# Pairing decode-batch matmuls in the sample indexer and in the attention tail

A Trainium2 kernel in Tile, reviewed for correctness before it was run.

## The reference

~~~python
import jax, jax.numpy as jnp
from jax import lax
import numpy as np
D_MODEL = 1024
BATCH = 1
SEQ = 1024
DEPTH = 2
DEC_BATCH = 8
DEC_SEQ = 8
PAST_LEN = 1024
PAGE_SIZE = 128
N_META = 16
EPS = 1e-6
MASK_NEG = -1e30
A_WIDTH = D_MODEL // 2
A_HEAD = 128
A_HEADS = A_WIDTH // A_HEAD
A_CHUNK = 64
B_WIDTH = D_MODEL // 2
CONV_W = 31
C_HEADS = 8
C_HEAD_DIM = 64
C_WIDTH = C_HEADS * C_HEAD_DIM
C_KV_HEADS = 2
C_KV_WIDTH = C_KV_HEADS * C_HEAD_DIM
IDX_HEADS = 4
IDX_DIM = 64
TOPK_MAX = 256
Q_BLOCK = 128
ROPE_THETA = 500000.0
ROT_DIM = C_HEAD_DIM // 4
IDX_SCALE = (IDX_HEADS * IDX_DIM) ** -0.5
IN_SIZES = (A_WIDTH, A_WIDTH, A_WIDTH, A_WIDTH, 2 * B_WIDTH, B_WIDTH, C_WIDTH, C_KV_WIDTH, C_KV_WIDTH, IDX_HEADS * IDX_DIM, IDX_DIM, IDX_HEADS, C_WIDTH, 3 * D_MODEL)
N_IN = sum(IN_SIZES)
F32 = jnp.float32
kernel_name = 'hybrid_hgrn2_conformer_dsa_step'
def rmsnorm(x, g):
    xf = x.astype(F32)
    y = xf * lax.rsqrt(jnp.mean(xf * xf, axis=-1, keepdims=True) + EPS)
    return (y * g.astype(F32)).astype(x.dtype)
def layernorm(x, g, b):
    xf = x.astype(F32)
    mu = jnp.mean(xf, axis=-1, keepdims=True)
    d = xf - mu
    var = jnp.mean(d * d, axis=-1, keepdims=True)
    return (d * lax.rsqrt(var + EPS) * g.astype(F32) + b.astype(F32)).astype(x.dtype)
def rope(x, pos):
    half = ROT_DIM // 2
    inv = ROPE_THETA ** (-jnp.arange(half, dtype=F32) * 2.0 / ROT_DIM)
    ang = pos.astype(F32)[:, None] * inv
    cos = jnp.cos(ang)[:, None, :]
    sin = jnp.sin(ang)[:, None, :]
    xf = x.astype(F32)
    x1 = xf[..., :half]
    x2 = xf[..., half:ROT_DIM]
    out = jnp.concatenate([x1 * cos - x2 * sin, x2 * cos + x1 * sin, xf[..., ROT_DIM:]], axis=-1)
    return out.astype(x.dtype)
def project(h, norm_g, w_in, b_in):
    u = rmsnorm(h, norm_g) @ w_in + b_in
    parts, start = [], 0
    for n in IN_SIZES:
        parts.append(u[..., start:start + n])
        start += n
    return parts
def hgrn_inputs(aq, af, ai, lb):
    shp = aq.shape[:-1] + (A_HEADS, A_HEAD)
    f = af.astype(F32)
    lb = lb.astype(F32)
    logf = jnp.log(lb + (1.0 - lb) * jax.nn.sigmoid(f))
    k = (1.0 - lb) * jax.nn.sigmoid(-f)
    q = jax.nn.silu(aq.astype(F32))
    return q.reshape(shp), k.reshape(shp), ai.astype(F32).reshape(shp), logf.reshape(shp)
def gla_chunk(S, q, k, v, logf):
    c = q.shape[1]
    b = jnp.cumsum(logf, axis=1)
    o_inter = jnp.einsum('bthk,bhkv->bthv', q * jnp.exp(b), S)
    causal = jnp.tril(jnp.ones((c, c), dtype=bool))[None, :, :, None, None]
    diff = b[:, :, None] - b[:, None, :]
    dec = jnp.exp(jnp.where(causal, diff, MASK_NEG))
    att = jnp.einsum('bthk,btshk,bshk->bths', q, dec, k)
    o_intra = jnp.einsum('bths,bshv->bthv', att, v)
    blast = b[:, -1]
    k_dec = k * jnp.exp(blast[:, None] - b)
    S_new = jnp.exp(blast)[..., None] * S + jnp.einsum('bchk,bchv->bhkv', k_dec, v)
    return S_new, o_inter + o_intra
def hgrn_prompt(q, k, v, logf):
    nb = q.shape[0]
    S0 = jnp.zeros((nb, A_HEADS, A_HEAD, A_HEAD), F32)
    S1, o_meta = gla_chunk(S0, q[:, :N_META], k[:, :N_META], v[:, :N_META], logf[:, :N_META])
    def to_chunks(a):
        a = a[:, N_META:]
        n = a.shape[1] // A_CHUNK
        return a.reshape((nb, n, A_CHUNK) + a.shape[2:]).swapaxes(0, 1)
    def step(S, xs):
        return gla_chunk(S, *xs)
    S_fin, o = lax.scan(step, S1, (to_chunks(q), to_chunks(k), to_chunks(v), to_chunks(logf)))
    o = o.swapaxes(0, 1).reshape(nb, -1, A_HEADS, A_HEAD)
    return jnp.concatenate([o_meta, o], axis=1), S_fin
def conformer_conv(glu_in, z, buf, conv_w, conv_b, ln_g, ln_b, conv_pw, w_pb):
    a, g = jnp.split(glu_in, 2, axis=-1)
    u = a * jax.nn.sigmoid(g)
    xp = jnp.concatenate([buf.astype(u.dtype), u], axis=1)
    y = lax.conv_general_dilated(xp, conv_w[:, None, :].astype(xp.dtype), window_strides=(1,), padding='VALID', dimension_numbers=('NWC', 'WIO', 'NWC'), feature_group_count=B_WIDTH) + conv_b
    y = jax.nn.silu(layernorm(y, ln_g, ln_b))
    out = ((y @ conv_pw) * jax.nn.silu(z)) @ w_pb
    return out, xp[:, xp.shape[1] - (CONV_W - 1):]
def index_scores(qi, wi, ki):
    s = jnp.einsum('bqhd,bsd->bqhs', qi.astype(F32), ki.astype(F32))
    return jnp.einsum('bqhs,bqh->bqs', jax.nn.relu(s), wi.astype(F32) * IDX_SCALE)
def select_keys(scores, allowed, n_sel):
    scores = jnp.where(allowed, scores, MASK_NEG)
    val, idx = lax.top_k(scores, n_sel)
    return idx, val > 0.5 * MASK_NEG
def gather_rows(x, idx):
    return jax.vmap(lambda xb, ib: xb[ib])(x, idx)
def sparse_attend(q, kg, vg, valid):
    nb, nq = q.shape[:2]
    qg = q.reshape(nb, nq, C_KV_HEADS, C_HEADS // C_KV_HEADS, C_HEAD_DIM).astype(F32)
    logits = jnp.einsum('bqhgd,bqnhd->bqhgn', qg, kg.astype(F32)) * (C_HEAD_DIM ** -0.5)
    logits = jnp.where(valid[:, :, None, None, :], logits, MASK_NEG)
    p = jax.nn.softmax(logits, axis=-1)
    o = jnp.einsum('bqhgn,bqnhd->bqhgd', p, vg.astype(F32))
    return o.reshape(nb, nq, C_WIDTH).astype(q.dtype)
def dsa_prompt(q, k, v, qi, ki, wi):
    nb, nt = q.shape[:2]
    n_sel = min(TOPK_MAX, nt // 4)
    n_blk = -(-nt // Q_BLOCK)
    tp = n_blk * Q_BLOCK
    def pad(a):
        return jnp.pad(a, [(0, 0), (0, tp - nt)] + [(0, 0)] * (a.ndim - 2))
    qP, qiP, wiP = pad(q), pad(qi), pad(wi)
    key_pos = jnp.arange(nt)
    def block(i):
        start = i * Q_BLOCK
        qb = lax.dynamic_slice_in_dim(qP, start, Q_BLOCK, axis=1)
        qib = lax.dynamic_slice_in_dim(qiP, start, Q_BLOCK, axis=1)
        wib = lax.dynamic_slice_in_dim(wiP, start, Q_BLOCK, axis=1)
        qpos = start + jnp.arange(Q_BLOCK)
        sc = index_scores(qib, wib, ki)
        idx, valid = select_keys(sc, key_pos[None, :] <= qpos[:, None], n_sel)
        return sparse_attend(qb, gather_rows(k, idx), gather_rows(v, idx), valid)
    out = lax.map(block, jnp.arange(n_blk))
    return out.transpose(1, 0, 2, 3).reshape(nb, tp, C_WIDTH)[:, :nt]
def dsa_sample(q, k_new, v_new, qi, ki_new, wi, cache_k, cache_v, cache_kidx, page_table):
    nb, ns = q.shape[:2]
    past = page_table.shape[1] * PAGE_SIZE
    n_keys = past + ns
    n_sel = min(TOPK_MAX, n_keys // 4)
    ki_past = cache_kidx[page_table].reshape(nb, past, IDX_DIM)
    ki_all = jnp.concatenate([ki_past.astype(ki_new.dtype), ki_new], axis=1)
    sc = index_scores(qi, wi, ki_all)
    allowed = jnp.arange(n_keys)[None, :] <= (past + jnp.arange(ns))[:, None]
    idx, valid = select_keys(sc, allowed, n_sel)
    is_past = idx < past
    pidx = jnp.minimum(idx, past - 1)
    phys = jax.vmap(lambda pt, ii: pt[ii])(page_table, pidx // PAGE_SIZE) * PAGE_SIZE + pidx % PAGE_SIZE
    nidx = jnp.clip(idx - past, 0, ns - 1)
    def fetch(pool, new):
        flat = pool.reshape((-1,) + pool.shape[2:])
        return jnp.where(is_past[..., None, None], flat[phys].astype(new.dtype), gather_rows(new, nidx))
    return sparse_attend(q, fetch(cache_k, k_new), fetch(cache_v, v_new), valid)
def layer_forward(h, pos, lw, past):
    (norm_g, w_in, b_in, lb, gn_g, conv_w, conv_b, ln_g, ln_b, conv_pw, w_pa, w_pb, w_pc, w_out) = lw
    (aq, af, ai, az, b_glu, bz, cq, ck, cv, cqi, cki, cw, cz, gate) = project(h, norm_g, w_in, b_in)
    nb, nt = h.shape[:2]
    qa, ka, va, logf = hgrn_inputs(aq, af, ai, lb)
    if past is None:
        oa, s_new = hgrn_prompt(qa, ka, va, logf)
        buf = jnp.zeros((nb, CONV_W - 1, B_WIDTH), h.dtype)
    else:
        cache_k, cache_v, cache_kidx, s_old, buf, page_table = past
        s_new, oa = gla_chunk(s_old.astype(F32), qa, ka, va, logf)
        s_new = s_new.astype(s_old.dtype)
    ya = (rmsnorm(oa, gn_g).reshape(nb, nt, A_WIDTH).astype(h.dtype) * jax.nn.silu(az)) @ w_pa
    yb, buf_new = conformer_conv(b_glu, bz, buf, conv_w, conv_b, ln_g, ln_b, conv_pw, w_pb)
    qc = rope(cq.reshape(nb, nt, C_HEADS, C_HEAD_DIM), pos)
    kc = rope(ck.reshape(nb, nt, C_KV_HEADS, C_HEAD_DIM), pos)
    vc = cv.reshape(nb, nt, C_KV_HEADS, C_HEAD_DIM)
    qi = rope(cqi.reshape(nb, nt, IDX_HEADS, IDX_DIM), pos)
    ki = rope(cki[:, :, None, :], pos)[:, :, 0]
    if past is None:
        oc = dsa_prompt(qc, kc, vc, qi, ki, cw)
    else:
        oc = dsa_sample(qc, kc, vc, qi, ki, cw, cache_k, cache_v, cache_kidx, page_table)
    yc = (oc * jax.nn.silu(cz)) @ w_pc
    ga, gb, gc = jnp.split(jax.nn.sigmoid(gate), 3, axis=-1)
    h = h + (ga * ya + gb * yb + gc * yc) @ w_out
    return h, (kc, vc, ki, s_new, buf_new)
def setup_inputs(seed: int = 0) -> dict:
    key = jax.random.key(seed)
    ks = jax.random.split(key, 32)
    n_pages = PAST_LEN // PAGE_SIZE
    used = DEC_BATCH * n_pages
    n_phys = used + max(1, used // 4)
    nrm = jax.random.normal
    page_table = jax.random.permutation(ks[0], n_phys)[:used].reshape(DEC_BATCH, n_pages).astype(jnp.int32)
    return {
        'x_prompt': nrm(ks[1], (BATCH, SEQ, D_MODEL), F32),
        'x_sample': nrm(ks[2], (DEC_BATCH, DEC_SEQ, D_MODEL), F32),
        'cache_k': nrm(ks[3], (DEPTH, n_phys, PAGE_SIZE, C_KV_HEADS, C_HEAD_DIM), F32),
        'cache_v': nrm(ks[4], (DEPTH, n_phys, PAGE_SIZE, C_KV_HEADS, C_HEAD_DIM), F32),
        'cache_kidx': nrm(ks[5], (DEPTH, n_phys, PAGE_SIZE, IDX_DIM), F32),
        'state_hgrn': 0.5 * nrm(ks[6], (DEPTH, DEC_BATCH, A_HEADS, A_HEAD, A_HEAD), F32),
        'state_conv': 0.5 * nrm(ks[7], (DEPTH, DEC_BATCH, CONV_W - 1, B_WIDTH), F32),
        'page_table': page_table,
        'meta_tokens': nrm(ks[8], (N_META, D_MODEL), F32),
        'norm_g': 1.0 + 0.05 * nrm(ks[9], (DEPTH, D_MODEL), F32),
        'w_in': nrm(ks[10], (DEPTH, D_MODEL, N_IN), F32) * D_MODEL ** -0.5,
        'b_in': 0.01 * nrm(ks[11], (DEPTH, N_IN), F32),
        'lb_logits': 0.5 * nrm(ks[12], (DEPTH, A_WIDTH), F32),
        'hgrn_norm_g': 1.0 + 0.05 * nrm(ks[13], (DEPTH, A_HEAD), F32),
        'conv_w': nrm(ks[14], (DEPTH, CONV_W, B_WIDTH), F32) * CONV_W ** -0.5,
        'conv_b': 0.01 * nrm(ks[15], (DEPTH, B_WIDTH), F32),
        'conv_ln_g': 1.0 + 0.05 * nrm(ks[16], (DEPTH, B_WIDTH), F32),
        'conv_ln_b': 0.01 * nrm(ks[17], (DEPTH, B_WIDTH), F32),
        'conv_pw': nrm(ks[18], (DEPTH, B_WIDTH, B_WIDTH), F32) * B_WIDTH ** -0.5,
        'w_pa': nrm(ks[19], (DEPTH, A_WIDTH, D_MODEL), F32) * A_WIDTH ** -0.5,
        'w_pb': nrm(ks[20], (DEPTH, B_WIDTH, D_MODEL), F32) * B_WIDTH ** -0.5,
        'w_pc': nrm(ks[21], (DEPTH, C_WIDTH, D_MODEL), F32) * C_WIDTH ** -0.5,
        'w_out': nrm(ks[22], (DEPTH, D_MODEL, D_MODEL), F32) * D_MODEL ** -0.5,
        'final_norm_g': 1.0 + 0.05 * nrm(ks[23], (D_MODEL,), F32),
    }
def reference(x_prompt, x_sample, cache_k, cache_v, cache_kidx, state_hgrn, state_conv, page_table, meta_tokens, norm_g, w_in, b_in, lb_logits, hgrn_norm_g, conv_w, conv_b, conv_ln_g, conv_ln_b, conv_pw, w_pa, w_pb, w_pc, w_out, final_norm_g):
    sm = jax.nn.softmax(lb_logits.astype(F32), axis=0)
    lb_all = jnp.cumsum(sm, axis=0) - sm[0]
    nbp = x_prompt.shape[0]
    meta = jnp.broadcast_to(meta_tokens[None].astype(x_prompt.dtype), (nbp, N_META, x_prompt.shape[2]))
    hp = jnp.concatenate([meta, x_prompt], axis=1)
    pos_p = jnp.arange(hp.shape[1])
    past = page_table.shape[1] * PAGE_SIZE
    pos_s = past + jnp.arange(x_sample.shape[1])
    hs = x_sample
    pk, pv, pki, ps, pc = [], [], [], [], []
    sk, sv, ski, ss, sc = [], [], [], [], []
    for l in range(DEPTH):
        lw = (norm_g[l], w_in[l], b_in[l], lb_all[l], hgrn_norm_g[l], conv_w[l], conv_b[l], conv_ln_g[l], conv_ln_b[l], conv_pw[l], w_pa[l], w_pb[l], w_pc[l], w_out[l])
        hp, (k1, v1, ki1, s1, c1) = layer_forward(hp, pos_p, lw, None)
        hs, (k2, v2, ki2, s2, c2) = layer_forward(hs, pos_s, lw, (cache_k[l], cache_v[l], cache_kidx[l], state_hgrn[l], state_conv[l], page_table))
        pk.append(k1); pv.append(v1); pki.append(ki1); ps.append(s1); pc.append(c1)
        sk.append(k2); sv.append(v2); ski.append(ki2); ss.append(s2); sc.append(c2)
    y_prompt = rmsnorm(hp, final_norm_g)[:, N_META:]
    y_sample = rmsnorm(hs, final_norm_g)
    return (y_prompt, y_sample, jnp.stack(pk), jnp.stack(pv), jnp.stack(pki), jnp.stack(ps), jnp.stack(pc), jnp.stack(sk), jnp.stack(sv), jnp.stack(ski), jnp.stack(ss), jnp.stack(sc))
_drawn_inputs = setup_inputs
def setup_inputs(seed=0):
    import zlib
    import numpy as np
    out = dict(_drawn_inputs(seed))
    spreads = {}
    factors = {'b_in': 2.905,
     'conv_b': 8.0,
     'conv_ln_g': 3.577,
     'conv_ln_b': 22.724,
     'hgrn_norm_g': 2.991}
    for name, (base, spread) in spreads.items():
        noise = np.random.default_rng([zlib.crc32(name.encode()), seed]).standard_normal(out[name].shape)
        drawn = base * np.exp(spread * noise) if base else spread * noise
        out[name] = __import__('jax').numpy.asarray(drawn.astype(out[name].dtype))
    for name, factor in factors.items():
        out[name] = (out[name] * factor).astype(out[name].dtype)
    return out
~~~

## The kernel before

This version passed the check below.

Parts that the change does not touch are left out, as marked.

~~~python
import numpy as np
import concourse.bass as bass
import concourse.tile as tile
import concourse.bacc as bacc
from concourse import mybir
import itertools
from contextlib import ExitStack
import concourse._compat as _compat
def _quiet(msg, *args, **kwargs):
    pass
_compat.warn_once_per_call_stack = _quiet
F32 = mybir.dt.float32
F32R = mybir.dt.float32r
BF16 = mybir.dt.bfloat16
I32 = mybir.dt.int32
U8 = mybir.dt.uint8
AF = mybir.ActivationFunctionType
OP = mybir.AluOpType
AX = mybir.AxisListType
PSUM = bass.MemoryType.PSUM
DRAM = bass.MemoryType.DRAM
DEPTH, D, NP, NS, NT = 2, 1024, 1040, 64, 1104
NIN = 8260
O_AQ, O_AF, O_AI, O_AZ, O_GA, O_GG, O_BZ = 0, 512, 1024, 1536, 2048, 2560, 3072
O_C, O_CZ, O_GATE = 3584, 4676, 5188
NTS = [(0, 384), (384, 384), (768, 336)]
TROWS = [128] * 8 + [80]
NEG = -1e30
EPS = 1e-6
STS = [(0, 240), (240, 432), (672, 432)]
CGROUPS = [(O_C + 512, 290), (O_C + 802, 290)]
BLK = {"af": 0, "aq": 4, "az": 8, "ga": 12, "gg": 16, "bz": 20, "v": 24, "q": 28, "cz": 32, "gate": 36, "pw": 60, "pa": 62,
       "pb": 66, "pc": 70, "out": 74}
BCOL = {"aq": 0, "af": 4, "v": 8, "az": 12, "ga": 16, "gg": 20, "bz": 24, "cz": 28, "gate": 32, "q": 217}
NVEC = 93 + 124 + 4
MASK = -2.0 ** 100
FILL = {"n0": 10, "n1": 3, "n2": 0, "s0": 7, "s1": 0, "s2": 3, "ic": 35, "ik": (0, 3, 7), "iq": 7, "is": (6, 4, 7, 6, 7, 7),
# ... lines 38 to 41 left out
SIDE = {"t0": (5000, 10000, 10000, 10000, 9300, 10000), "tr": (4200, 4200, 4200, 4200, 4200, 4200, 4200, 2000, 0),
# ... lines 43 to 45 left out
KSEL = 4
KEEP = 24
EDGE = {mybir.EngineType.DVE, mybir.EngineType.Activation}
ORD = {mybir.EngineType.PE}
CPK = 16
_CONST = {}
def _layout():
    rope_theta, rot, half = 500000.0, 16, 8
    pos = np.concatenate([np.arange(NP), 1024 + np.tile(np.arange(8), 8)]).astype(np.float32)
# ... lines 55 to 63 left out
    rope = np.stack([np.tile(c.T, (16, 1)), np.concatenate([np.tile(-s.T, (8, 1)), np.tile(s.T, (8, 1))], 0)])
# ... lines 65 to 130 left out
CONST, COFF, ROPE = _layout()
NCONST = CONST.shape[1]
SCOFF = {}
# ... lines 134 to 137 left out
SCN = _o
def trunk(tc, a, o, depth=DEPTH):
    nc = tc.nc
    V, S, G, T, Y = nc.vector, nc.scalar, nc.gpsimd, nc.tensor, nc.sync
# ... lines 142 to 144 left out
    cst = es.enter_context(tc.tile_pool(name="cst", bufs=1))
    dram = es.enter_context(tc.tile_pool(name="dram", bufs=1, space=DRAM))
    big = es.enter_context(tc.tile_pool(name="big", bufs=1))
    wst = es.enter_context(tc.tile_pool(name="wst", bufs=2))
    sm = es.enter_context(tc.tile_pool(name="sm", bufs=4))
    spl = es.enter_context(tc.tile_pool(name="spl", bufs=2))
    pmm = es.enter_context(tc.tile_pool(name="pmm", bufs=2, space=PSUM))
    ptp = es.enter_context(tc.tile_pool(name="ptp", bufs=3, space=PSUM))
    pac = es.enter_context(tc.tile_pool(name="pac", bufs=1, space=PSUM))
    plg = es.enter_context(ExitStack())
    pair = []
    def banks(n):
        plg.close()
        pair[:] = [plg.enter_context(tc.tile_pool(name="plg", bufs=n, space=PSUM))]
    banks(1)
    def mmt():
        return pmm.tile([128, 512], F32, name="mm", tag="mm")
# ... lines 162 to 164 left out
    def lgt():
        return pair[0].tile([128, 1024], F32, name="lg", tag="lg")
    def tpt():
        return ptp.tile([128, 512], F32, name="tp", tag="tp")
    def spt(pool=None):
        return (pool or spl).tile([128, NT], F32, name="sp", tag="sp")
    def wtile(nm, dt=F32R, pool=None):
        return (pool or wst).tile([128, 8, 128], dt, name=nm, tag=nm)
    def act_(out, in_, fn, **kw):
        S.activation(out, in_, fn, **kw)
    XH = big.tile([128, 8, NT], F32R, name="xh", tag="xh")
    XL = big.tile([128, 8, NT], F32R, name="xl", tag="xl")
    def dtile(nm, shape):
        return dram.tile(shape, F32, name=nm, tag=nm)
# ... lines 179 to 188 left out
    def cload(names, nm, eng):
        off = COFF[names[0]][0]
        w = COFF[names[-1]][0] + COFF[names[-1]][1] - off
        t = cst.tile([128, w], F32, name=nm, tag=nm)
        eng.dma_start(t, a["const"][:, off:off + w])
        return {n: t[:, COFF[n][0] - off:COFF[n][0] - off + COFF[n][1]] for n in names}
    onesr = cst.tile([128, 128], F32R, name="ones", tag="ones")
    ones = f(onesr)
    eps = cst.tile([128, 1], F32, name="eps", tag="eps")
    V.memset(eps, EPS)
    vec = cst.tile([128, depth, NVEC], F32, name="vec", tag="vec")
# ... lines 200 to 203 left out
    def lower_bounds():
        for l in range(1, depth):
            pv = pvs[0][0]
            l0, l1 = pv[:, 77:81], pv[:, 81:85]
            w = cst.tile([128, 6, 4], F32, name="lbw", tag="lbw")
# ... lines 209 to 245 left out
    class Early:
# ... lines 247 to 257 left out
        def part(self, bi, c, g, w, slot):
# ... lines 259 to 261 left out
            X = XL if bi else XH
# ... lines 263 to 266 left out
            while len(self.gts) < 3 and self.ahead:
                cb, c1, g1 = self.ahead.pop(0)
                p0, pn = self.groups[g1]
                self.gts.append(self.pool.tile([128, 368], F32, name="eg", tag="eg", bufs=3)[:, 0:pn])
                Y.dma_start(self.gts[-1], fD["gate"][8 * cb + c1, :, p0:p0 + pn])
            gt = self.gts.pop(0)
            for k in range(4):
# ... lines 274 to 276 left out
                if k == 3:
                    zc = self.z[:, sl]
                    to = self.pool.tile([128, 368], F32, name="eb", tag="eb")[:, 0:nn] if bi else zc
# ... lines 280 to 287 left out
    def stream(l, pv, chunks, groups, slot, early, lead, more):
# ... lines 289 to 305 left out
        for i, g in parts:
# ... lines 307 to 321 left out
            H, L = ([x[:, k, sl] for k in range(8)] for x in (XH, XL))
# ... lines 323 to 383 left out
    def inverse(parts, nn, tmp):
# ... lines 385 to 392 left out
        r = sm.tile([128, 4], F32, name="rt", tag="rt")[0:m, 0:n]
        act_(r, pc[0:m, 0:n], AF.Sqrt, scale=1.0 / D, bias=eps[0:m, 0:1])
        V.reciprocal(r, r)
        dg = tmp.tile([128, n, 128], F32, name="dg", tag="dg", bufs=2)[0:m, :, 0:m]
# ... lines 397 to 402 left out
    def norm_group(H, pv, g, r, tmp, pool="1357", lag=0):
# ... lines 404 to 406 left out
        for k in range(8 + lag):
            if k < 8:
                t = tmp.tile([128, 384], F32, name="xn", tag="xn", bufs=2 + lag)[:, 0:nn]
# ... lines 410 to 417 left out
    hpool = st0.enter_context(tc.tile_pool(name="hp", bufs=1))
    tmp0 = st0.enter_context(tc.tile_pool(name="ntmp", bufs=2))
    one = tmp0.tile([128, 128], F32, name="one", tag="one", bufs=1)
    V.memset(one, 1.0)
    S.copy(onesr, one)
    H0 = hpool.tile([128, 8, NT], F32, name="hT", tag="hT")
# ... lines 424 to 427 left out
    def squares(g, out, lag=0):
        n0, nn = NTS[g]
        sqs = []
        for k in range(7 + lag):
            for _ in range(2 if k == 0 else k < 7):
                sqs.append(tmp0.tile([128, 384], F32, name="sq", tag="sq", bufs=5)[:, 0:nn])
# ... lines 434 to 437 left out
            elif j > 0:
                nxt = tmp0.tile([128, 384], F32, name="acc", tag="acc", bufs=2)[:, 0:nn]
# ... lines 440 to 470 left out
    def constants():
        consts.update(cload(("rc", "rs", "cm80", "selw", "cols", "hsel", "bd", "p16"), "cb", S))
        for dt, names in ((U8, ("lv", "lv8")), (BF16, ("selm", "caus"))):
            off, w = COFF[names[0]][0], sum(COFF[n][1] for n in names)
            t = cst.tile([128, w], dt, name=f"c{names[0]}", tag=f"c{names[0]}")
            raw = tmp0.tile([128, 768], F32, name="raw", tag="raw")[:, 0:w]
# ... lines 477 to 480 left out
        ptr = cst.tile([128, 8], I32, name="ptr", tag="ptr")
        S.dma_start(ptr, a["ptr"])
        rowid = consts["rowid"] = cst.tile([128, depth, 8], I32, name="rowid", tag="rowid")
        for l in range(depth):
            V.tensor_scalar(rowid[:, l], ptr, 16.0, consts["p16"][:, l:l + 1], op0=OP.mult, op1=OP.add)
    def layer(l, hst, late):
# ... lines 487 to 517 left out
        cvp = cvs.enter_context(tc.tile_pool(name="cv1", bufs=1, side="right"))
# ... lines 519 to 525 left out
        ctp = ctr.enter_context(tc.tile_pool(name="ctr", bufs=1, side="right"))
        CTr = ctp.tile([128, 9, 580], F32, name="CTr", tag="CTr")
        cproj(l, CTr, taps)
        scp = scs.enter_context(tc.tile_pool(name="scp", bufs=1))
        SC = scp.tile([128, SCN], F32, name="SC", tag="SC")
        SC8 = scp.tile([128, NT], F32, name="SC8", tag="SC8")
# ... lines 532 to 534 left out
        tk1 = tks.enter_context(tc.tile_pool(name="tk1", bufs=1))
# ... lines 536 to 538 left out
        with tc.tile_pool(name="cvn", bufs=3, side="right") as cn:
            conv_norm(pv, cn, fill, side)
        cvs.close()
        pwp = tks.enter_context(tc.tile_pool(name="pwp", bufs=1))
        with tc.tile_pool(name="hg1", bufs=1, side="right") as h1:
# ... lines 544 to 549 left out
        mbp = mbs.enter_context(tc.tile_pool(name="mbp", bufs=1, side="right"))
        MB = mbp.tile([128, SCN], BF16, name="MB", tag="MB")
        MB8 = mbp.tile([128, NT], BF16, name="MB8", tag="MB8")
        with tc.tile_pool(name="tk2", bufs=1) as tk2:
# ... lines 554 to 560 left out
        early.pool = ers.enter_context(tc.tile_pool(name="erl", bufs=1))
# ... lines 562 to 567 left out
    def cproj(l, CTr, taps):
        with tc.tile_pool(name="cpk", bufs=CPK, side="right") as cpk, tc.tile_pool(name="cpr", bufs=2, side="right") as cpr, \
                tc.tile_pool(name="cpt", bufs=2, side="right") as cpt:
            for gi, (c0, w) in enumerate(CGROUPS):
                brep = cpr.tile([128, 290], F32, name="brep", tag="brep")
                Y.dma_start(brep[:, 0:w], a["b_in"][l, c0:c0 + w].partition_broadcast(128))
                ch, cl = [], []
                for k2 in range(4):
                    cr = cpr.tile([128, 2, 290], F32, name="cr", tag="cr")
                    Y.dma_start(cr[:, :, 0:w], a["wc"][l, gi, k2])
                    for k in range(2):
                        h_ = cpk.tile([128, 290], F32R, name="ch", tag="ch")
                        l_ = cpk.tile([128, 290], F32R, name="cl", tag="cl")
# ... lines 581 to 601 left out
    def rope_q():
        qv = fD["q"].rearrange("c (k f) n -> c k f n", k=2)
        rv = [rD[64 * h:64 * h + 64].rearrange("(c k e) n -> c k e n", c=4, k=2) for h in range(2)]
        with tc.tile_pool(name="rq", bufs=1) as rq:
            R, X, C, N = (rq.tile([128, NT], F32, name=nm, tag=nm) for nm in ("R", "X", "C", "N"))
# ... lines 607 to 619 left out
    def rope(x, nh, t, rows, tmp, parts):
        cb = rc[0:rows, t, :].unsqueeze(1).to_broadcast([rows, nh, 16])
        sb = rs[0:rows, t, :].unsqueeze(1).to_broadcast([rows, nh, 16])
        A = tmp.tile([128, 9, 16], F32, name="rA", tag="rA", bufs=1)
        B = tmp.tile([128, 9, 16], F32, name="rB", tag="rB", bufs=1)
# ... lines 625 to 629 left out
    def indexer(l, CTr, SC, SC8, fill, taps):
        with tc.tile_pool(name="ixc", bufs=1) as xc, tc.tile_pool(name="ixt", bufs=2) as xt:
            KIH = xc.tile([128, NT], F32R, name="KIH", tag="KIH")
            KIL = xc.tile([128, NT], F32R, name="KIL", tag="KIL")
            ki8 = xc.tile([64, 80], F32, name="ki8", tag="ki8")
            kk = xt.tile([128, 1152], F32, name="rl", tag="rl").rearrange("p (t c) -> p t c", t=9)
# ... lines 636 to 638 left out
            for t0 in range(0, 9, 4):
                n = min(4, 9 - t0)
                ps, w = tpt(), 0
                for t in range(t0, t0 + n):
                    T.transpose(ps[:, w:w + TROWS[t]], kk[0:TROWS[t], t], ident[0:TROWS[t], 0:TROWS[t]])
                    w += TROWS[t]
                sl = slice(128 * t0, 128 * t0 + w)
                for e in (slice(0, 64), slice(64, 128)):
                    S.copy(KIH[e, sl], ps[0:64, 0:w])
                    S.copy(KIL[e, sl], ps[64:128, 0:w])
                if t0 == 8:
                    V.tensor_tensor(ki8, f(KIH[0:64, sl]), f(KIL[0:64, sl]), op=OP.add)
                fill("ik", t0 // 4)
            wsc = xc.tile([128, 9, 4], F32, name="wsc", tag="wsc")
            V.tensor_scalar(wsc[:, 0:8], CTr[:, 0:8, 576:580], 0.0625, None, op0=OP.mult)
            V.tensor_scalar(wsc[0:80, 8], CTr[0:80, 8, 576:580], 0.0625, None, op0=OP.mult)
            taps("tk")
            def qstack(t, rows):
                ps = tpt()
# ... lines 658 to 660 left out
                q = xt.tile([128, 2, 2, 128], F32R, name="qs", tag="qs")
# ... lines 662 to 667 left out
                return q, lo, hi
            def qk(dst, q, h, rows, c0, c1):
                j, e = divmod(h, 2)
                T.matmul(dst, q[:, j, e, 0:rows], KIH[:, c0:c1], start=True, stop=False)
                T.matmul(dst, q[:, j, e, 0:rows], KIL[:, c0:c1], start=False, stop=True)
            ws = xc.tile([128, 3, 80], F32, name="ws", tag="ws")
            psw = tpt()
# ... lines 675 to 678 left out
            for g in range(3):
                m = 128 if g < 2 else 64
                w4 = sm.tile([128, 4], F32, name="w4", tag="w4")
                w1 = sm.tile([128, 1], F32, name="w1", tag="w1")
# ... lines 683 to 686 left out
            for i in range(7, 1, -1):
                n = 128 * (i + 1)
                q = nxt[0]
                dst = SC[:, SCOFF[i]:SCOFF[i] + n]
                for h in range(4):
                    ps = lgt()
# ... lines 693 to 698 left out
                    rl = xt.tile([128, 1152], F32, name="rl", tag="rl")
                    act_(rl[:, 0:n], ps[:, 0:n], AF.Relu)
                    taps("ti", 7 - i)
                    if h == 0:
                        V.tensor_scalar(dst, rl[:, 0:n], wsc[:, i, 0:1], None, op0=OP.mult)
                    else:
                        V.scalar_tensor_tensor(dst, rl[:, 0:n], wsc[:, i, h:h + 1], dst, op0=OP.mult, op1=OP.add)
                dg = SC[:, SCOFF[i] + n - 128:SCOFF[i] + n]
                G.affine_select(dg, dg, pattern=[[-1, 128]], base=0, channel_multiplier=1, compare_op=OP.is_ge, fill=NEG)
            _, lo8, hi8 = nxt
            qs8 = xc.tile([64, 8, 4, 8], F32, name="qs8", tag="qs8")
            qt8 = xc.tile([128, 4, 16], F32R, name="qt8", tag="qt8")
            for j in range(2):
                for e, src in ((0, lo8), (1, hi8)):
                    S.copy(qs8[:, :, 2 * j + e, :], src[:, j, 16:80].rearrange("p (b q) -> p b q", q=8))
# ... lines 714 to 717 left out
            CH = ((0, 512), (512, 1024), (1024, NT))
            def gather(g, r):
                m = 128 if g < 2 else 64
                pg, pc = lgt(), pac.tile([128, 512], F32, name="ac", tag="ac")
                for (c0, c1), dst in zip(CH, (pg[0:80, 0:512], pg[0:80, 512:1024], pc[0:80, 0:80])):
                    T.matmul(dst, ws[0:m, g, :], r[0:m, c0:c1], start=True, stop=True)
                if g == 0:
                    S.copy(SC8[0:80, 0:1024], pg[0:80])
# ... lines 726 to 730 left out
            kraw = sample_kidx(l, 0, xt)
            for g in range(2):
                ps = lgt()
                for b in range(4):
                    bb = 4 * g + b
                    ki = kraw()
                    taps("ts")
                    if bb < 7:
                        kraw = sample_kidx(l, bb + 1, xt)
                    fill("ib")
                    lq = qs8[:, bb].rearrange("p h q -> p (h q)")
                    for c0 in (0, 512):
                        T.matmul(ps[32 * b:32 * b + 32, c0:c0 + 512], lq, ki[:, c0:c0 + 512], start=True, stop=True)
                px = tpt()
                T.matmul(px[:, 0:80], qs8[:, 4 * g:4 * g + 4].rearrange("p b h q -> p (b h q)"), ki8, start=True, stop=True)
                r = xt.tile([128, 1152], F32, name="rl", tag="rl")
                act_(r[:, 0:1024], ps, AF.Relu)
                act_(r[:, 1024:NT], px[:, 0:80], AF.Relu)
                fill("ir")
                gather(g, r)
                fill("ig")
            ps = lgt()
            px = tpt()
            lq = qt8.rearrange("p h q -> p (h q)")
            for (c0, c1), dst in zip(CH, (ps[0:64, 0:512], ps[0:64, 512:1024], px[0:64, 0:80])):
                T.matmul(dst, lq, KIH[:, c0:c1], start=True, stop=False)
                T.matmul(dst, lq, KIL[:, c0:c1], start=False, stop=True)
            r = xt.tile([128, 1152], F32, name="rl", tag="rl")
            act_(r[0:64, 0:1024], ps[0:64], AF.Relu)
            act_(r[0:64, 1024:NT], px[0:64, 0:80], AF.Relu)
            fill("ir")
            gather(2, r)
    def gather_rows(dst, cache, l, bb):
        src = cache.rearrange("l n (g s) h d -> (l n g) (s h d)", s=8) if len(cache.shape) == 5 else \
            cache.rearrange("l n (g s) d -> (l n g) (s d)", s=8)
        G.indirect_dma_start(out=dst, out_offset=None, in_=src,
                             in_offset=bass.IndirectOffsetOnAxis(ap=rowid[:, l, bb:bb + 1], axis=0))
    def sample_kidx(l, bb, xt):
        raw = xt.tile([128, 8, 64], F32, name="kir", tag="kir")
        gather_rows(raw.rearrange("p s d -> p (s d)"), a["cache_kidx"], l, bb)
        ps = tpt()
        for j in range(4):
            T.transpose(ps[:, 128 * j:128 * j + 128], raw[:, 2 * j:2 * j + 2, :].rearrange("p j d -> p (j d)"), ident)
        def keys():
            ki = xt.tile([64, 1024], F32, name="kib", tag="kib", bufs=1)
            kv = ki.rearrange("p (n j e) -> p e j n", j=4, e=2)
            S.copy(kv[:, 0], ps[0:64].rearrange("p (j n) -> p j n", j=4))
            S.copy(kv[:, 1], ps[64:128].rearrange("p (j n) -> p j n", j=4))
            return ki
        return keys
    def segments(SC, SC8):
        return [(SC8[0:80], NT, 80)] + [(SC[:, SCOFF[i]:SCOFF[i] + 128 * (i + 1)], 128 * (i + 1), 128) for i in range(2, 8)]
    def topk(SC, SC8, t1):
        F = t1.tile([128, 7], I32, name="F", tag="F")
        segs = segments(SC, SC8)
        def steps(j0, j1):
            M = t1.tile([128, 7], I32, name="M", tag=f"M{j0}")
            cnt = t1.tile([128, 7], F32, name="cnt", tag=f"cnt{j0}")
            g = slice(j0, j1)
            V.memset(cnt[:, g], 0.0)
            V.memset(F[:, g], 0)
            for bit in range(31, -1, -1):
                for j in range(j0, j1):
                    s, n, rows = segs[j]
                    jk = t1.tile([128, NT], BF16, name="jk", tag="jk")
# ... lines 796 to 803 left out
    def topk_masks(SC, SC8, MB, MB8, F, t1):
        v = F.bitcast(F32)
        cnt = t1.tile([128, 7], F32, name="cnt", tag="cnt")
        need = t1.tile([128, 7], F32, name="need", tag="need")
        mbs = [MB8[0:80]] + [MB[:, SCOFF[i]:SCOFF[i] + 128 * (i + 1)] for i in range(2, 8)]
        for j, (s, n, rows) in enumerate(segments(SC, SC8)):
            r = slice(0, rows)
            le = t1.tile([128, NT], BF16, name="le", tag="jk")
            eq = t1.tile([128, NT], BF16, name="eq", tag="eq")
            cs = t1.tile([128, NT], F32, name="cs", tag="cs")
# ... lines 814 to 824 left out
    def attention(l, lo, MB, MB8, fill):
        with ExitStack() as st:
            ac = st.enter_context(tc.tile_pool(name="atc", bufs=1))
            at = st.enter_context(tc.tile_pool(name="att", bufs=2))
            prs = st.enter_context(ExitStack())
            pp = prs.enter_context(tc.tile_pool(name="atp", bufs=8))
            def ptile(nm="P"):
                return pp.tile([128, 1024], F32, name=nm, tag="P")
            kr, vr = ptile("kr"), ptile("vr")
            kvv = kvD[0:8].rearrange("t p c -> p t c")
            Y.dma_start(kr.rearrange("p (t c) -> p t c", t=8), kvv[:, :, 0:128])
            Y.dma_start(vr.rearrange("p (t c) -> p t c", t=8), kvv[:, :, 128:256])
            KD = [ac.tile([128, 1024], F32R, name=f"KD{k}", tag=f"KD{k}") for k in range(2)]
            KL = [ac.tile([128, 1024], F32R, name=f"KL{k}", tag=f"KL{k}") for k in range(2)]
            for hf in range(2):
                ps = tpt()
                for j in range(4):
                    T.transpose(ps[:, 128 * j:128 * j + 128], kr[:, 512 * hf + 128 * j:512 * hf + 128 * j + 128], ident)
                sl = slice(512 * hf, 512 * hf + 512)
                for k in range(2):
                    e = slice(64 * k, 64 * k + 64)
                    S.copy(KD[k][0:64, sl], ps[e])
                    V.tensor_copy(KD[k][64:128, sl], ps[e])
                    for d in (slice(0, 64), slice(64, 128)):
                        V.tensor_tensor(KL[k][d, sl], ps[e], f(KD[k][d, sl]), op=OP.subtract)
            VS = [ac.tile([128, 8, 128], F32R, name=f"VS{k}", tag=f"VS{k}") for k in range(2)]
            vv = vr.rearrange("p (t c) -> p t c", t=8)
            for k in range(2):
                own, other = (slice(64 * e, 64 * e + 64) for e in (k, 1 - k))
                S.copy(VS[k][:, :, own], vv[:, :, own])
                G.tensor_tensor(VS[k][:, :, other], vv[:, :, own], f(VS[k][:, :, own]), op=OP.subtract)
            def queries(i):
                qr = at.tile([128, 4, 128], F32, name="qr", tag="qr", bufs=1)
                Y.dma_start(qr, fD["q"][:, :, 128 * i:128 * i + 128].rearrange("c p n -> p c n"))
                def halves(k):
                    Q = at.tile([128, 4, 128], F32R, name="Q", tag="Q")
                    own, other = (slice(64 * e, 64 * e + 64) for e in (k, 1 - k))
                    act_(Q[own], qr[own], AF.Copy, scale=0.125)
                    V.scalar_tensor_tensor(Q[other], qr[own], 0.125, f(Q[own]), op0=OP.mult, op1=OP.subtract)
# ... lines 864 to 866 left out
            def scores(Q, i, k, c):
                n = 128 * (i + 1)
                p = ptile()
                nm = sm.tile([128, 4], F32, name="nm", tag="nm")
# ... lines 871 to 875 left out
                for j, (c0, c1) in enumerate(parts):
                    ps = pair[0].tile([128, 512], F32, name="sc", tag="sc")[:, 0:c1 - c0]
# ... lines 878 to 881 left out
                    else:
                        mb = caus[:, 0:1].to_broadcast([128, 128]) if j else caus
                    to = nm[:, 0:1] if j == len(parts) - 1 else nm[:, 1:2]
                    V.tensor_tensor_reduce(p[:, c0:c1], ps, mb, -1.0, least, op0=OP.add, op1=OP.min, accum_out=to)
                    least = to
# ... lines 887 to 890 left out
            def values(P, i, k, oc):
                def turned(kt):
# ... lines 893 to 895 left out
                    ph = at.tile([128, 512], F32R, name="ph", tag="ph", bufs=3)
                    pl = at.tile([128, 512], F32R, name="pl", tag="pl", bufs=3)
# ... lines 898 to 900 left out
                acc = pac.tile([128, 512], F32, name="ac", tag="ac")
                ahead = [turned(0)]
                yield
                for kt in range(i + 1):
                    if kt == 0 and i:
                        ahead.append(turned(1))
                        yield
                    if kt + 2 <= i:
                        ahead.append(turned(kt + 2))
                    ph, pl = ahead.pop(0)
                    T.matmul(acc, VS[k][:, kt, :], ph, start=(kt == 0), stop=False)
                    T.matmul(acc, VS[k][:, kt, :], pl, start=False, stop=(kt == i))
                    yield
                own, other = (slice(64 * e, 64 * e + 64) for e in (k, 1 - k))
                oce = oc[own].rearrange("p c n -> p (c n)")
                S.copy(oce, acc[other])
                V.tensor_tensor(oce, acc[own], oce, op=OP.add)
                if k:
                    gated(oc, 128 * i, 128)
                    Y.dma_start(ocD[:, :, 128 * i:128 * i + 128].rearrange("c p n -> p c n"), oc)
            def gated(oc, n0, nn):
                p0 = max(lo - n0, 0)
                cz = at.tile([128, 4, 128], F32, name="czt", tag="cz", bufs=1)[:, :, p0:nn]
# ... lines 924 to 927 left out
            Q = split(0)
            fill("aq")
            for i in range(7, -1, -1):
                oc = at.tile([128, 4, 128], F32, name="oc", tag="oc", bufs=1)
                for k in range(2):
# ... lines 933 to 937 left out
                    P = []
# ... lines 939 to 949 left out
                    Q = Qn
# ... lines 951 to 954 left out
            attend_tail(l, MB8, ac, at, prs.enter_context(tc.tile_pool(name="akv", bufs=2)), gated, fill)
    def attend_tail(l, MB8, ac, at, akv, gated, fill):
        qr = at.tile([128, 4, 128], F32, name="qr", tag="qr", bufs=1)[:, :, 0:80]
        Y.dma_start(qr, fD["q"][:, :, 1024:NT].rearrange("c p n -> p c n"))
        kv8 = at.tile([80, 256], F32, name="kv8", tag="kv8", bufs=1)
# ... lines 960 to 962 left out
        kT8 = at.tile([128, 80], F32, name="kT8", tag="kT8", bufs=1)
        S.copy(kT8, pk[:, 0:80])
        qb = at.tile([128, 8, 2, 4, 8], F32, name="qb", tag="Q")
        qt = at.tile([128, 2, 4, 16], F32, name="qt", tag="pl", bufs=3)
        G.memset(qb, 0.0)
        G.memset(qt, 0.0)
        for k in range(2):
            r = slice(64 * k, 64 * k + 64)
            for c in range(4):
                act_(qb[r, :, k, c, :], qr[r, c, 16:80].rearrange("p (b q) -> p b q", q=8), AF.Copy, scale=0.125)
                act_(qt[r, k, c, :], qr[r, c, 0:16], AF.Copy, scale=0.125)
        oc = at.tile([128, 4, 80], F32, name="oc8", tag="ph", bufs=3)
        kvv = kvD[0:8].rearrange("t p c -> p t c")
        def load(g):
            raw = []
            for e in range(2 if g < 4 else 1):
                kr = akv.tile([128, 1024], F32, name="kr", tag="kr")
                vr = akv.tile([128, 1024], F32, name="vr", tag="vr", bufs=6)
                if g < 4:
                    gather_rows(kr, a["cache_k"], l, 2 * g + e)
                    gather_rows(vr, a["cache_v"], l, 2 * g + e)
                else:
                    Y.dma_start(kr.rearrange("p (t c) -> p t c", t=8), kvv[:, :, 0:128])
                    Y.dma_start(vr.rearrange("p (t c) -> p t c", t=8), kvv[:, :, 128:256])
                raw.append((kr, vr))
            return raw
        def keys(g, raw):
            kv = []
            for e, (kr, vr) in enumerate(raw):
                kc = ac.tile([128, 1024], F32, name="kc", tag=f"KD{e}")
                for hf in range(2):
# ... lines 994 to 996 left out
                    if g < 4:
                        dst = kc.rearrange("p (n s) -> p s n", s=8)[:, 4 * hf:4 * hf + 4]
                    else:
                        dst = kc.rearrange("p (s n) -> p s n", s=8)[:, 4 * hf:4 * hf + 4]
                    (S.copy if hf else V.tensor_copy)(dst, pk.rearrange("p (s n) -> p s n", s=4))
                    fill("tk")
                kv.append((kc, vr))
            return kv
        def scores(gi, g, kv):
            ps = lgt()
            px = tpt()
            for c0, c1, dst in ((0, 512, ps[:, 0:512]), (512, 1024, ps[:, 512:1024]), (1024, NT, px[:, 0:80])):
                T.matmul(dst, selm[0:80, g, :], MB8[0:80, c0:c1], start=True, stop=False)
                for e, (kc, _) in enumerate(kv):
                    b = 2 * g + e
                    rhs = kc[:, c0:c1] if c0 < 1024 else kT8
                    if g == 4:
                        T.matmul(dst, qt.rearrange("p k c q -> p (k c q)"), rhs, start=False, stop=True)
                    else:
                        T.matmul(dst[64 * e:64 * e + 64], qb[:, b].rearrange("p k c q -> p (k c q)"), rhs,
                                 start=False, stop=True)
            p = ac.tile([128, 1024], F32, name="p8", tag=("KL0", "VS1")[gi % 2])
            px2 = at.tile([128, 80], F32, name="px2", tag="px2", bufs=1)
            st = sm.tile([128, 8], F32, name="st", tag="st")
            V.tensor_reduce(st[:, 0:1], ps, AX.X, OP.max)
            V.tensor_reduce(st[:, 1:2], px[:, 0:80], AX.X, OP.max)
            V.tensor_tensor(st[:, 2:3], st[:, 0:1], st[:, 1:2], op=OP.max)
            V.tensor_scalar(st[:, 2:3], st[:, 2:3], -1.0, None, op0=OP.mult)
            act_(p, ps, AF.Exp, bias=st[:, 2:3], accum_out=st[:, 3:4])
            act_(px2, px[:, 0:80], AF.Exp, bias=st[:, 2:3], accum_out=st[:, 4:5])
            V.tensor_tensor(st[:, 5:6], st[:, 3:4], st[:, 4:5], op=OP.add)
            V.reciprocal(st[:, 6:7], st[:, 5:6])
            return p, px2, st
        def turned(g, p, px2):
            pT = ac.tile([128, 1024], F32, name="pT", tag="VS0")
            pTx = at.tile([80, 128], F32, name="pTx", tag="pTx", bufs=1)
            for hf in range(2):
                pk = tpt()
                for j in range(4):
                    kt = 4 * hf + j
                    T.transpose(pk[:, 128 * j:128 * j + 128],
                                p[:, 128 * kt:128 * kt + 128] if g == 4 else p.rearrange("p (n s) -> p s n", s=8)[:, kt],
                                ident)
                (S.copy if hf else V.tensor_copy)(pT[:, 512 * hf:512 * hf + 512], pk)
            pk = tpt()
            T.transpose(pk[0:80, 0:128], px2, ident)
            S.copy(pTx, pk[0:80, 0:128])
            return pT, pTx
        def values(g, kv, pT, pTx, st):
            acc = pac.tile([128, 512], F32, name="ac", tag="ac")
            for e, (_, vr) in enumerate(kv):
                r = slice(64 * e, 64 * e + 64) if g < 4 else slice(0, 128)
                m = r.stop - r.start
                for kt in range(8):
                    T.matmul(acc[r, 0:128], pT[:, 128 * kt + r.start:128 * kt + r.start + m], vr[:, 128 * kt:128 * kt + 128],
                             start=(kt == 0), stop=False)
                T.matmul(acc[r, 0:128], pTx[:, r], kv8[:, 128:256], start=False, stop=True)
            on = at.tile([128, 64], F32, name="on", tag="on", bufs=1)
            step = 64 if g == 4 else 32
            for j in range(128 // step):
                r, k = slice(step * j, step * j + step), j % 2
                V.tensor_scalar(on[r], acc[r, 64 * k:64 * k + 64], st[r, 6:7], None, op0=OP.mult)
            return on
        def outputs(g, on):
            po = tpt()
            T.transpose(po[0:64, 0:128], on, ident)
            for k in range(2):
                r = slice(64 * k, 64 * k + 64)
                if g == 4:
                    S.copy(oc[r, :, 0:16], po[0:64, 64 * k:64 * k + 64].rearrange("p (c q) -> p c q", c=4))
                else:
                    src = po[0:64, 0:128].rearrange("p (e k c q) -> p e k c q", e=2, k=2, c=4)
                    for e in range(2):
                        b = 2 * g + e
                        S.copy(oc[r, :, 16 + 8 * b:24 + 8 * b], src[:, e, k])
        order = (4, 0, 1, 2, 3)
        raw = load(4)
        fill("tl")
        nxt = keys(4, raw)
        raw = load(0)
        last = None
        for gi, g in enumerate(order):
            kv = nxt
            p, px2, st = scores(gi, g, kv)
            fill("ts", gi)
            if last:
                on = values(*last)
                fill("tt", gi)
            if gi < 4:
                nxt = keys(order[gi + 1], raw)
            if gi < 3:
                raw = load(order[gi + 2])
            if last:
                outputs(last[0], on)
            fill("tp", gi)
            last = (g, kv, *turned(g, p, px2), st)
        fill("tp", 5)
        on = values(*last)
# ... lines 1095 to 1098 left out
    def hgrn_head(l, h, pv, h1, fill, side):
        def flat(t):
            return t.rearrange("p a b -> p (a b)")[:, 0:NT]
        Q = h1.tile([128, NT], F32, name="hQ", tag="hQ")
        K = h1.tile([128, NT], F32, name="hK", tag="hK")
        Gt = h1.tile([128, NT], F32, name="hG", tag="hG")
        VK = h1.tile([128, 9, 128], F32, name="VK", tag="VK")
        A = h1.tile([128, 8, 128], F32, name="hA", tag="hA")
        A8 = h1.tile([80, 80], F32, name="hA8", tag="hA8")
        TT = h1.tile([128, 1104], F32, name="hT_", tag="hT_")
        s0 = h1.tile([128, 8, 128], F32, name="s0", tag="s0")
        az = h1.tile([128, NT], F32, name="az", tag="az")
# ... lines 1111 to 1115 left out
        sg = h1.tile([128, NT], F32, name="sg", tag="KT")
# ... lines 1117 to 1124 left out
        sz = h1.tile([128, NT], F32, name="sz", tag="St")
# ... lines 1126 to 1142 left out
        pr = h1.tile([128, 552], F32, name="pr", tag="vbd")
# ... lines 1144 to 1146 left out
        def halves(x, tag, eng):
            t = h1.tile([128, 2, x.shape[1]], F32R, name="hl", tag=tag)
# ... lines 1149 to 1152 left out
        def total(ps, xs, sl):
            for j, x in enumerate(xs):
                T.matmul(ps, onesr[0:128, 0:ps.shape[0]], x[:, sl], start=(j == 0), stop=(j == 1))
        def diagonal(xs):
# ... lines 1157 to 1216 left out
        KT, St = (h1.tile([128, 9, 128], F32, name=nm, tag=nm) for nm in ("KT", "St"))
# ... lines 1218 to 1240 left out
        oa = h1.tile([128, NT], F32, name="oa", tag="hG")
        at = pac.tile([128, 512], F32, name="ac", tag="ac")
# ... lines 1243 to 1253 left out
        sq = h1.tile([128, 1024], F32, name="osq", tag="hA")
        st = h1.tile([128, 16], F32, name="ost", tag="ost")
# ... lines 1256 to 1258 left out
        sq8 = h1.tile([128, 80], F32, name="osq8", tag="osq8")
# ... lines 1260 to 1280 left out
        vbd = h1.tile([80, 8, 128], F32, name="vbd", tag="vbd")
# ... lines 1282 to 1291 left out
    def conv(l, pv, cw, c1):
        def gated(c):
            up = c1.tile([128, 1070], F32, name="up", tag="up", bufs=2)
            us = c1.tile([128, 8, 38], F32, name="us", tag="us", bufs=2)
            y = c1.tile([128, NT], F32, name="cy", tag="cy", bufs=2)
            sr = c1.tile([128, 2, 8, 30], F32, name="sr", tag="sr")
# ... lines 1298 to 1327 left out
    def conv_norm(pv, cn, fill, side):
        def group(g):
            n0, nn = NTS[g]
            y, sq = (cn.tile([128, 4, 384], F32, name=nm, tag=nm)[:, :, 0:nn] for nm in ("ny", "nsq"))
# ... lines 1332 to 1370 left out
    def pointwise(l, pwp):
        pw = []
        for i in range(2):
            wr = wtile("wr", F32)
            wh, wl = (pwp.tile([128, 8, 128], F32R, name=nm, tag=f"{nm}{i}") for nm in ("ph", "pl"))
# ... lines 1376 to 1380 left out
    def conv_out(l, pv, pw, groups, fill, masks):
        with tc.tile_pool(name="cv2", bufs=2) as c2:
            def load(g):
                n0, nn = groups[g]
                sl = slice(n0, n0 + nn)
                yg, bz, BH, BL = (c2.tile([128, 4, 384], dt, name=nm, tag=nm, bufs=bf)[:, :, 0:nn]
# ... lines 1387 to 1414 left out
    def merge(l, pv, groups, fill, before):
        last = l == depth - 1
        hst = ExitStack()
        zp = hst.enter_context(tc.tile_pool(name="mz", bufs=1, side="right"))
        z = zp.tile([128, 8, NT], F32, name="z", tag="z")
        ZL = [zp.tile([128, 4, NT], F32R, name=f"zl{j}", tag=f"zl{j}") for j in range(2)]
        with tc.tile_pool(name="m2", bufs=4) as m2, tc.tile_pool(name="m3", bufs=2) as m3, \
# ... lines 1422 to 1436 left out
            for cp in range(4):
                ws = wpair(l, BLK["pc"] + cp)
                for c in (2 * cp, 2 * cp + 1):
                    for n0, nn in groups:
                        sl = slice(n0, n0 + nn)
                        gt, za = (m2.tile([128, 384], F32, name=nm, tag=nm, bufs=4)[:, 0:nn] for nm in ("gt", "za"))
# ... lines 1443 to 1455 left out
        ntmp = hst.enter_context(tc.tile_pool(name="ntmp", bufs=2, side="right"))
        def norms(gs, acc, sqs):
            if gs == (2,) and not last:
                yield "n0"
# ... lines 1460 to 1475 left out
        for gs in ((0, 1), (2,)):
            c0, c1 = groups[gs[0]][0], sum(groups[gs[-1]])
            acc = {g: ntmp.tile([128, 384], F32, name="acc", tag="acc") for g in gs}
            sqs = {}
            for c in range(8):
# ... lines 1481 to 1483 left out
                for g in gs:
# ... lines 1485 to 1488 left out
                    sq = acc[g] if c == 0 else ntmp.tile([128, 384], F32, name="sq", tag="sq")
# ... lines 1490 to 1544 left out
_OUTS = [("y", (8, 128, NT)), ("kv", (DEPTH, NT, 256)), ("ki", (DEPTH, NT, 64)), ("p_hgrn", (DEPTH, 4, 128, 128)),
# ... lines 1546 to 1554 left out
def kernel(**inputs):
# ... lines 1556 to 1558 left out
    for name, x in _arrange({k: np.asarray(v) for k, v in inputs.items()}).items():
        arrays[f"in_{name}"] = x
        a[name] = nc.dram_tensor(f"in_{name}", x.shape, mybir.dt.from_np(x.dtype), kind="ExternalInput").ap()
    for name, shape in _OUTS:
        o[name] = nc.dram_tensor(f"out_{name}", shape, F32, kind="ExternalOutput").ap()
# ... lines 1564 to 1568 left out
~~~

## The change

The change gives the PE pairs of small matmuls that use different parts of the array. In the indexer, two decode batches' index keys share one 128-partition `kib` tile, one in each half. The query stack `qs8` is copied into both halves, so two K=64 products can sit in different row groups. In the attention tail, the mask matmuls are issued before the key matmuls, and the two batches' value accumulations alternate over `kt` so that neighbouring matmuls use different column halves.

~~~diff
--- before.py
+++ after.py
@@ -705,13 +705,14 @@
                         V.scalar_tensor_tensor(dst, rl[:, 0:n], wsc[:, i, h:h + 1], dst, op0=OP.mult, op1=OP.add)
                 dg = SC[:, SCOFF[i] + n - 128:SCOFF[i] + n]
                 G.affine_select(dg, dg, pattern=[[-1, 128]], base=0, channel_multiplier=1, compare_op=OP.is_ge, fill=NEG)
             _, lo8, hi8 = nxt
-            qs8 = xc.tile([64, 8, 4, 8], F32, name="qs8", tag="qs8")
+            qs8 = xc.tile([128, 8, 4, 8], F32, name="qs8", tag="qs8")
             qt8 = xc.tile([128, 4, 16], F32R, name="qt8", tag="qt8")
             for j in range(2):
                 for e, src in ((0, lo8), (1, hi8)):
-                    S.copy(qs8[:, :, 2 * j + e, :], src[:, j, 16:80].rearrange("p (b q) -> p b q", q=8))
+                    for r in (slice(0, 64), slice(64, 128)):
+                        S.copy(qs8[r, :, 2 * j + e, :], src[:, j, 16:80].rearrange("p (b q) -> p b q", q=8))
             for h in range(4):
                 j, e = divmod(h, 2)
                 S.copy(qt8[0:64, h, :], (lo8 if e == 0 else hi8)[:, j, 0:16])
                 V.tensor_tensor(qt8[64:128, h, :], (lo8 if e == 0 else hi8)[:, j, 0:16], f(qt8[0:64, h, :]), op=OP.subtract)
@@ -727,23 +728,29 @@
                 else:
                     V.tensor_tensor(SC8[0:80, 0:1024], SC8[0:80, 0:1024], pg[0:80], op=OP.add)
                     V.tensor_tensor(SC8[0:80, 1024:NT], SC8[0:80, 1024:NT], pc[0:80, 0:80], op=OP.add)
             fill("iw")
-            kraw = sample_kidx(l, 0, xt)
+            kraw = [sample_kidx(l, e, xt) for e in range(2)]
             for g in range(2):
                 ps = lgt()
-                for b in range(4):
-                    bb = 4 * g + b
-                    ki = kraw()
+                for b in (0, 2):
+                    ki = xt.tile([128, 1024], F32, name="kib", tag="kib", bufs=1)
+                    for e in range(2):
+                        kraw[e](ki[64 * e:64 * e + 64])
                     taps("ts")
-                    if bb < 7:
-                        kraw = sample_kidx(l, bb + 1, xt)
+                    if 4 * g + b < 6:
+                        kraw = [sample_kidx(l, 4 * g + b + 2 + e, xt) for e in range(2)]
                     fill("ib")
-                    lq = qs8[:, bb].rearrange("p h q -> p (h q)")
-                    for c0 in (0, 512):
-                        T.matmul(ps[32 * b:32 * b + 32, c0:c0 + 512], lq, ki[:, c0:c0 + 512], start=True, stop=True)
+                    taps("ts")
+                    fill("ib")
+                    for n in range(2):
+                        for e in range(2):
+                            r, c0 = slice(64 * e, 64 * e + 64), 512 * (n ^ e)
+                            T.matmul(ps[32 * (b + e):32 * (b + e) + 32, c0:c0 + 512],
+                                     qs8[r, 4 * g + b + e].rearrange("p h q -> p (h q)"), ki[r, c0:c0 + 512],
+                                     start=True, stop=True)
                 px = tpt()
-                T.matmul(px[:, 0:80], qs8[:, 4 * g:4 * g + 4].rearrange("p b h q -> p (b h q)"), ki8, start=True, stop=True)
+                T.matmul(px[:, 0:80], qs8[0:64, 4 * g:4 * g + 4].rearrange("p b h q -> p (b h q)"), ki8, start=True, stop=True)
                 r = xt.tile([128, 1152], F32, name="rl", tag="rl")
                 act_(r[:, 0:1024], ps, AF.Relu)
                 act_(r[:, 1024:NT], px[:, 0:80], AF.Relu)
                 fill("ir")
@@ -770,14 +777,12 @@
         gather_rows(raw.rearrange("p s d -> p (s d)"), a["cache_kidx"], l, bb)
         ps = tpt()
         for j in range(4):
             T.transpose(ps[:, 128 * j:128 * j + 128], raw[:, 2 * j:2 * j + 2, :].rearrange("p j d -> p (j d)"), ident)
-        def keys():
-            ki = xt.tile([64, 1024], F32, name="kib", tag="kib", bufs=1)
+        def keys(ki):
             kv = ki.rearrange("p (n j e) -> p e j n", j=4, e=2)
             S.copy(kv[:, 0], ps[0:64].rearrange("p (j n) -> p j n", j=4))
             S.copy(kv[:, 1], ps[64:128].rearrange("p (j n) -> p j n", j=4))
-            return ki
         return keys
     def segments(SC, SC8):
         return [(SC8[0:80], NT, 80)] + [(SC[:, SCOFF[i]:SCOFF[i] + 128 * (i + 1)], 128 * (i + 1), 128) for i in range(2, 8)]
     def topk(SC, SC8, t1):
@@ -1004,10 +1009,12 @@
             return kv
         def scores(gi, g, kv):
             ps = lgt()
             px = tpt()
-            for c0, c1, dst in ((0, 512, ps[:, 0:512]), (512, 1024, ps[:, 512:1024]), (1024, NT, px[:, 0:80])):
+            dsts = ((0, 512, ps[:, 0:512]), (512, 1024, ps[:, 512:1024]), (1024, NT, px[:, 0:80]))
+            for c0, c1, dst in dsts:
                 T.matmul(dst, selm[0:80, g, :], MB8[0:80, c0:c1], start=True, stop=False)
+            for c0, c1, dst in dsts:
                 for e, (kc, _) in enumerate(kv):
                     b = 2 * g + e
                     rhs = kc[:, c0:c1] if c0 < 1024 else kT8
                     if g == 4:
@@ -1043,14 +1050,14 @@
             S.copy(pTx, pk[0:80, 0:128])
             return pT, pTx
         def values(g, kv, pT, pTx, st):
             acc = pac.tile([128, 512], F32, name="ac", tag="ac")
-            for e, (_, vr) in enumerate(kv):
-                r = slice(64 * e, 64 * e + 64) if g < 4 else slice(0, 128)
-                m = r.stop - r.start
-                for kt in range(8):
-                    T.matmul(acc[r, 0:128], pT[:, 128 * kt + r.start:128 * kt + r.start + m], vr[:, 128 * kt:128 * kt + 128],
+            rs = [slice(64 * e, 64 * e + 64) if g < 4 else slice(0, 128) for e in range(len(kv))]
+            for kt in range(8):
+                for r, (_, vr) in zip(rs, kv):
+                    T.matmul(acc[r, 0:128], pT[:, 128 * kt + r.start:128 * kt + r.stop], vr[:, 128 * kt:128 * kt + 128],
                              start=(kt == 0), stop=False)
+            for r in rs:
                 T.matmul(acc[r, 0:128], pTx[:, r], kv8[:, 128:256], start=False, stop=True)
             on = at.tile([128, 64], F32, name="on", tag="on", bufs=1)
             step = 64 if g == 4 else 32
             for j in range(128 // step):
~~~

## The check

The check is the build for the chip, then a run in the instruction-level simulator with its race detector on. The run must end, and the outputs must be finite and agree with the reference within bounds. The ways it can end:

A. it passes
B. a data race: two accesses to the same memory (SBUF, PSUM or DRAM) that nothing orders, a PSUM bank conflict among them
C. a semaphore race: a wait that different increments can meet, or an increment or clear that is not ordered with a wait and can change what the wait sees
D. deadlock or hang: instructions wait on each other for ever, whether the build finds the cycle, the simulator stops, or the run times out
E. NaN or inf turns up in an output or on the way
F. wrong values: finite, but they differ from the reference by more than the check allows
G. a read of memory that was never written or still holds another tile's data, or an access out of bounds
H. the build refuses the kernel: no space, an operand or instruction that the hardware rules do not allow, or a check of the builder such as low-precision accumulation
I. the chip stops the program with an error

## The review, before the run

**`ptp` slots (3, tag `tp`), the main risk.** Each `sample_kidx` holds a `tpt()` bank until its `keys` copies run, and now two are held instead of one.
- At the refill, `kraw[e](ki[...])` has already emitted the copies of the old pair. The first new bank takes the third slot. The second waits for the old pair's S.copy, which needs only earlier matmuls.
- At `px = tpt()` in g=0, batches 4 and 5 hold two banks and px takes the third. Both earlier pairs have been copied out by then.
- px is read by `act_(r[:, 1024:NT], px...)` before `fill("ir")`, and `gather` uses only `lgt` and `pac`.
- Live banks peak at 3 of 3 in program order, so the visible code has no cycle.
- This would break only if a hidden `fill` or `taps` step kept a `tp` bank across calls. The visible projection helper is `mmt` from `pmm`, but the body of `stream` is not shown.

**`kir` (2 slots).** A pair uses both. The next pair's gathers wait for transposes already emitted earlier on the PE. Safe.

**`kib` (1 slot).** The next pair's first copy waits for the four matmuls of the previous pair, which are earlier in the code. Both halves are fully written: 4·128 elements for each of two parities, or 1024 columns per partition. SBUF cost stays at 4 KiB per partition.

**Trip counts.** The guard `4 * g + b < 6` loads pairs (2,3), (4,5) and (6,7) after the initial (0,1). No batch is skipped or repeated. `taps("ts")` and `fill("ib")` still run eight times each.

**`qs8`.** The r, j and e loops fill all four heads in both halves, so no byte is unwritten. `lo8` and `hi8` are read before any later `tpt()` needs their slot. The px matmul is narrowed to `qs8[0:64, ...]` to match the 64-row `ki8`.

**Row-tiled matmuls.** Operands `qs8[r]` and `ki[r]` both start at partition 0 or 64. Outputs start at 32·(b+e), that is 0, 32, 64 or 96, all legal tile positions.
- For b=0 the order is (rows 0, quadrant 0, bank 0), (rows 64, quadrant 1, bank 1), (rows 0, quadrant 0, bank 1), (rows 64, quadrant 1, bank 0).
- The second and third share a bank across row tiles but not a quadrant. The Trainium skill's PSUM page measures the row-tile collision on one bank × quadrant, and e=0 and e=1 never share a quadrant.
- Every product is a complete start/stop group, so no partial sum is at risk.

**`scores` in the tail.** Three `start=True` mask groups are now open together, in the two banks of `ps` and in px's bank. Each clears only its own bank. The accumulating matmuls follow on the in-order PE, and the reductions read after all of them. The px slot is needed earlier, but nothing that frees it depends on the key matmuls.

**`values` in the tail.** Two accumulation groups are now open at once in one `acc` bank. This would be wrong if the second `start` cleared the first group's written-bits.
- Rows 0–63 are quadrants 0–1 and rows 64–127 are quadrants 2–3. By the Trainium skill's PSUM page, the cleared region is the bank times the quadrants written, so the groups are independent.
- Each group starts once at kt=0 and ends once with the `pTx` matmul.
- For g=4, `kv` has one entry and `rs` is `[slice(0, 128)]`. `128 * kt + r.stop` equals the old `r.start + m`.
- `vr` lifetimes still fit six buffers: two current, two next and two loading.

**Names.** `r` is rebound to the `rl` tile before `act_` and `gather`. The reuse of `n` has no visible later reader.

**Numerics.** Every product and per-element accumulation order is unchanged.

The least trusted place is `ptp` at three live banks together with the hidden fill code. The interleaved groups in `acc` come next.

A 82%, B 4%, C 1%, D 5%, E 1%, F 3%, G 1%, H 3%, I 0%.

Forecast: A.

## The result

The version passed the check. It also gave the right result on a Trainium2 chip.

## Which parts matter

Each of these was run through the same check:

- the change without its part at lines 709 to 709 (from `qs8 = xc.tile([64, 8, 4, 8], F32, name="qs8", tag="qs8")`) of the kernel before: was refused by the build ("IndexError: slice (Some(64), Some(128), None) for dimension 0 is out of range [0, 64] for [64, 8, 4, 8] /   line 1572, in kernel: trunk(tc, a, o) /   line 1515, in trunk: hst, late = layer(l, hst, late)")

## Why

**What the partial run settles.** One part was taken out alone: the widening of `qs8` to 128 partitions. The build then refused the kernel with "slice (Some(64), Some(128), None) for dimension 0 is out of range [0, 64] for [64, 8, 4, 8]". The first such slice in code order is `S.copy(qs8[r, :, 2 * j + e, :], ...)`; the tool text shown does not say which line raised it. The widening is therefore needed by the rest of the change. None of the other parts was taken out alone.

**Row pairing in the indexer.** Batch `4 * g + b + e` has its keys in `ki[64 * e:64 * e + 64]`, and its query is read from the same rows, `qs8[r, 4 * g + b + e]`. Both operands of one matmul start at partition 0 or both at 64, so one row position fits them. The copy loop over `r` fills both halves for every `j` and `e`, so all four heads are written in each half. The `px` matmul is cut to `qs8[0:64, ...]` because `ki8` has only 64 rows. With the full tile the contraction lengths would be 128 and 64 (not run).

**PSUM in the indexer.** `c0 = 512 * (n ^ e)` gives these four outputs for `b = 0`:
- rows 0, quadrant 0, bank 0
- rows 64, quadrant 1, bank 1
- rows 0, quadrant 0, bank 1
- rows 64, quadrant 1, bank 0

Two row tiles never write the same bank and quadrant, since `32 * (b + e)` separates them. Writing both batches to one quadrant of one bank from different row tiles would have risked a collision (not run).

**Slots.** `ptp` has three banks. After `kraw[e](...)` is emitted for a pair, the next pair is loaded. Its first bank can be the free third one. Its second waits for a copy earlier in code. That copy waits for the single `kib` slot, which is released by matmuls of the pair before, also earlier in code. At `px = tpt()` in `g = 0`, batches 4 and 5 hold two banks and `px` takes the third; `act_` reads it before any later `tpt()` shown. Loading the next pair before the copies would have asked for four banks (not run). `kir` has two slots; each is released by transposes that come earlier in code.

**Trips.** The guard `4 * g + b < 6` loads pairs (2,3), (4,5) and (6,7) after (0,1). A guard of `< 7` would have asked for batches 8 and 9 (not run).

**Interleaved groups in the tail.** In `values`, the rows 0–63 and rows 64–127 groups are now open together in one bank of `acc`, each with its own `start=(kt == 0)`. By the rule the review relies on, a start clears the bank only on the quadrants written: 0–1 for one group and 2–3 for the other. Had the two groups shared a quadrant but written different columns of the bank, the second start would have cleared the first group's bits, and the first group's `kt = 1` product would have replaced its `kt = 0` partial sum (not run). The slice ending in `128 * kt + r.stop` equals the old bound, and each element still adds in the same order.

**Mask first in `scores`.** The three starts go to three different banks, so none clears another's bits. The key matmuls come later on the in-order PE.

**Not settled.** The pass shows that the left-out `fill` and `taps` bodies fit beside two held `tp` banks in this order, but not with how much room. No timing is shown, so whether the pairing made the kernel faster is open.

## On a chip

A simulator pass alone leaves open whether row-tiled matmuls collide in a PSUM bank, and whether a start really clears written-bits only on the quadrants it writes. The PSUM page of the Trainium skill gives the second as measured on trn2; on the first it gives a measured collision of row tiles in one bank and quadrant, and quotes a vendor rule against different row tiles in one bank at the same time that does not mention quadrants. Here the stated chip run also gave the right result, so for this version no fault is known on those two points.

## The review in hindsight

The forecast was right. Two steps decided it. One was the `ptp` count with real numbers: two banks held by the key pair, a third for `px`, and each wait traced to a copy or matmul earlier in code. The other was the quadrant argument for the two open groups in `acc`.

The bank and quadrant listing for `512 * (n ^ e)` was also worked out rather than assumed. The check that `qs8` is filled in both halves touches the one part that a run showed to be needed.

One statement was too narrow: "This would break only if a hidden `fill` or `taps` step kept a `tp` bank across calls." With two banks held by `kraw`, a step that needed two `tp` banks at once inside a single call could also have had to wait. The pass shows that no such trouble arose, and it did not change the forecast.

## What to carry to other kernels

When a prefetch is doubled, recount the slots of every tag it holds at the fullest point, and check that each wait for a slot ends in an instruction earlier in code.
When two accumulation groups, each with its own start, are interleaved in one PSUM bank, check that their output rows lie in different 32-partition quadrants, because on trn2 a start clears written-bits per bank and quadrant.
When a matmul moves to the upper partitions, both operands must be there: widen or copy the stationary tile with it, or the build may refuse the slice, as it did here.
